# A change to a kernel

A Trainium2 kernel in raw Bass. Each change is traced through the code before it is run; then its result is given, and at the end why.

## The inputs

From the reference program:

~~~python
D_MODEL = 1024
BATCH = 1
SEQ = 256
DEPTH = 1
GRID_W = 64
CTX_LEN = 256
N_HEADS = 16
Q_RANK = 256
KV_RANK = 128
NOPE_DIM = 64
ROPE_DIM = 32
V_DIM = 64
ROPE_THETA = 10000.0
Q_BLOCK = 128
ATTN_SCALE = (NOPE_DIM + ROPE_DIM) ** -0.5
CONV_CH = D_MODEL
CONV_WIDTH = 31
CONV_HALF = CONV_WIDTH // 2
P_HEADS = 8
N_KEYS = 128
N_EXPERTS = N_KEYS * N_KEYS
P_DK = 256
P_TOPK = 16
P_CHUNK = 128
EPS = 1e-6
OFF_Q = 0
OFF_KV = Q_RANK
OFF_CONV = Q_RANK + KV_RANK + ROPE_DIM
OFF_GATE = OFF_CONV + 2 * CONV_CH
N_IN = OFF_GATE + 2 * D_MODEL
CHUNK = 64
QBLOCK = 128
SB_HEADS = 8
SB_HEAD_DIM = 64
SB_WIDTH = SB_HEADS * SB_HEAD_DIM
HG_HEADS = 8
HG_KDIM = 64
HG_VDIM = 64
HG_WIDTH = HG_HEADS * HG_KDIM
HG_VWIDTH = HG_HEADS * HG_VDIM
N_BRANCHES = 2
N_GROUPS = 4
EXPERTS_PER_GROUP = 4
N_EXPERTS_2 = N_GROUPS * EXPERTS_PER_GROUP
TOP_K_INNER = 2
D_EXPERT = 512
IN_COLS = 3 * SB_WIDTH + 2 * HG_WIDTH + 2 * HG_VWIDTH + N_BRANCHES * D_MODEL
_drawn_inputs = setup_inputs
def setup_inputs(seed=0):
    out = dict(first_inputs(seed))
    for name, value in second_inputs(seed + 1).items():
        if name != "x":
            out[name + "_2"] = value
    return out
def setup_inputs(seed=0):
    import zlib
    import numpy as np
    out = dict(_drawn_inputs(seed))
    spreads = {}
    factors = {'q_norm_g': 8.0,
     'kv_norm_g': 3.707,
     'conv_b': 2.738,
     'conv_ln_g': 2.699,
     'conv_ln_b': 5.574,
     'ln1_g_2': 3.234,
     'hg_norm_g_2': 15.208,
     'hg_lb_logits_2': 6.24,
     'b_router_expert_2': 59.312,
     'final_g_2': 7.487,
     'ln2_g_2': 8.0,
     'b_router_group_2': 8.0}
    for name, (base, spread) in spreads.items():
        noise = np.random.default_rng([zlib.crc32(name.encode()), seed]).standard_normal(out[name].shape)
        drawn = base * np.exp(spread * noise) if base else spread * noise
        out[name] = __import__('jax').numpy.asarray(drawn.astype(out[name].dtype))
    for name, factor in factors.items():
        out[name] = (out[name] * factor).astype(out[name].dtype)
    return out
~~~

## The kernel

This version passes the check below. Parts that the changes do not touch are left out, as marked.

~~~python
from contextlib import ExitStack
import numpy as np
import concourse.bass as bass
from concourse import mybir
F32 = mybir.dt.float32
I32 = mybir.dt.int32
U32 = mybir.dt.uint32
ALU = mybir.AluOpType
ACT = mybir.ActivationFunctionType
AX = mybir.AxisListType
P = 128
D = 1024
T = 256
TT = T // P
K = D // P
# ... lines 16 to 19 left out
HEADS, NOPE, ROPE, VD = 16, 64, 32, 64
Q_RANK, KV_RANK = 256, 128
ATTN_SCALE = (NOPE + ROPE) ** -0.5
TAPS = 31
# ... lines 24 to 27 left out
SBH, SBD = 8, 64
# ... lines 29 to 43 left out
NVEC = _at
STREAM, BLOCKS = {}, 0
# ... lines 46 to 51 left out
STATS = ["x", "ctx", "q", "kv", "mean", "var", "x1", "x2", "xb", "hg0", "hg1", "x3", "x4"]
# ... lines 53 to 79 left out
def tile_plan():
# ... lines 81 to 93 left out
    at = {}
# ... lines 95 to 116 left out
def build(nc, w, out):
    readers, TILE, ATT = tile_plan()
    order = attention_order()
    with ExitStack() as ctx:
        def sb(name, shape, dt=F32):
            return ctx.enter_context(nc.sbuf_tensor(name, shape, dt))
        def sem(name):
            return ctx.enter_context(nc.semaphore(name))
        ring = [sb(f"ring{i}", [P, SLOT]) for i in range(RING)]
        xT = sb("xT", [P, K, T])
        hT = sb("hT", [P, K, T])
        arena = sb("arena", [P, 32768])
        work = sb("work", [P, 2048])
        cst = sb("cst", [P, 642])
        vec = sb("vec", [P, NVEC])
        pick = sb("pick", [P, 3, T])
        mod = sb("mod", [P, 48, 2])
        cT = sb("cT", [P, K, 2])
        cS = sb("cS", [P, K, 2])
        gx = sb("gx", [P, 4, K])
# ... lines 137 to 141 left out
        ident, ones, iota = cst[:, 0:128], cst[:, 128:256], cst[:, 256:384]
        pick2 = cst[:, 640:642]
        rope_tab = cst[:, 384:640]
        def vcol(name, i=0, n=1):
            return vec[:, VEC[name][0] + i:VEC[name][0] + i + n]
# ... lines 147 to 156 left out
        hcT, sq, cxn, ctxT = ar(0, K, T), ar(2048, K, T), ar(4096, K, T), ar(6144, K, T)
# ... lines 158 to 185 left out
        conv_w = pick[:].rearrange("p a t -> p (a t)")[:, 0:K * TAPS]
        xn = ar(14336, K, T)
        csq = ar(12288, K, T)
# ... lines 189 to 197 left out
        sq2 = ar(2304, K, T)
# ... lines 199 to 226 left out
        def aux(i):
            return psY[:, 512 * i:512 * (i + 1)]
        w_loaded = [sem(f"w_loaded{i}") for i in range(RING)]
        w_used = sem("w_used")
        in_c, in_x, in_ctx, in_small = sem("in_c"), sem("in_x"), sem("in_ctx"), sem("in_small")
# ... lines 232 to 234 left out
        stat_ready, stat_used = sem("stat_ready"), sem("stat_used")
        sq_ready, inv_ready, rstd_ready = sem("sq_ready"), sem("inv_ready"), sem("rstd_ready")
        dve_step, act_step, pool_step = sem("dve_step"), sem("act_step"), sem("pool_step")
        c_silu = sem("c_silu")
# ... lines 239 to 245 stand in the diff
        csig_ready, glu_used = sem("csig_ready"), sem("glu_used")
        conv_ready, convc_ready, convn_ready = sem("conv_ready"), sem("convc_ready"), sem("convn_ready")
# ... lines 248 to 253 left out
        x_ready = sem("x_ready")
# ... lines 255 to 262 left out
        blk2 = {n: sem("r2_" + n) for n in ("qks", "vs", "qh", "sig", "ih", "gh", "gates")}
# ... lines 264 to 277 left out
        out_ready, stored = sem("out_ready"), sem("stored")
# ... lines 279 to 282 left out
        def _(sp):
# ... lines 284 to 302 left out
            for name, src in (("early_u", "early_u"), ("early_v", "early_v"), ("peer", "tables")):
                at, n = STREAM[name], w[src].shape[0]
                with sp.Fori(0, n // RING) as it:
                    for j in range(RING):
                        sp.wait_ge(w_used, it * RING + (at + j - RING + 1))
# ... lines 308 to 319 left out
            def expert_load(j, src):
                sp.dma_start(mslot[j][:, 0:SLOT], src).then_inc(m_loaded[j], 16)
# ... lines 322 to 328 stand in the diff
            turns = sp.value_load(rounds[0:1, 1:2], min_val=PAIRS, max_val=PAIRS * ROUNDS)
            with sp.Fori(1, turns) as n:
# ... lines 331 to 339 stand in the diff
                pe.wait_ge(w_loaded[idx % RING], 16 * (idx // RING + 1))
                return ring[idx % RING]
            def tile(n):
                if n >= 4:
# ... lines 344 to 351 stand in the diff
                return last
            def stat(name, lhs, parts, n=T, frees=0):
                i = STATS.index(name)
                if i >= 2:
                    pe.wait_ge(stat_used, i - 1)
# ... lines 357 to 367 stand in the diff
                    pe.wait_ge(mparts_copied, b - 1)
                ps = aux(2 + b % 2)
                for k in range(K):
                    at = 32 * (k % 4)
                    last = nc.tensor.matmul(ps[at:at + 2, :], cS[:, k, :], wt[:, k * 512:(k + 1) * 512],
                                            start=k < 4, stop=k >= 4)
                    if k == 0 and frees:
                        last.then_inc(w_used, frees)
                last.then_inc(mparts_ready, 1)
            def modulation_sums(n, b):
                ps = tile(n)
                for i in range(2):
                    pe.wait_ge(mparts_copied, b + i + 1)
                    for f in range(4):
                        at = 8 * i + 2 * f
                        last = group(ps[:, at:at + 2], [(mparts[:, i, f * P:(f + 1) * P], pick2)])
# ... lines 384 to 404 stand in the diff
            for kind, n in first_order():
                at = STREAM["glu_gate_mod2"]
                if kind == "part":
                    modulation(4 + n, at + 2 * n + 1, 1)
                elif kind == "mod2_":
                    modulation_sums(TILE[f"mod2_{n}"], 4 + 2 * n)
                else:
                    wt = use(at + 4 * (n // 2) + 2 * (kind == "gate"))
                    pair(TILE[f"{kind}{n}"], wt, 2 * (n % 2), hT, 1 - n % 2)
                if (kind, n) == ("glu", 1):
                    pe.wait_ge(sq_ready, 3)
                    stat("q", ones, chunks(sq[:, 0:2, :]))
                    pe.wait_ge(sq_ready, 4)
# ... lines 418 to 420 left out
            for m in range(8):
                ps = tile(TILE["q"] + m)
                group(ps[:, 0:T], proj(wt, 2 * m, cqn, 2048, 2), 1 if m == 0 else 0)
                group(ps[:, T:2 * T], proj(wt, 2 * m + 1, cqn, 2048, 2)).then_inc(tile_ready, 1)
            wt = use(STREAM["w_ukv"])
            pe.wait_ge(qkv_norm_ready, 3)
            for h in range(HEADS):
                ps = tile(TILE["k"] + h)
                group(ps[0:NOPE, :], [(wt[:, h * NOPE:(h + 1) * NOPE], ckvn)]).then_inc(tile_ready, 1)
# ... lines 430 to 437 left out
            for kind, n in order:
                if kind == "S":
                    h, t = divmod(n, TT)
                    ps = tile(ATT[kind, n])
                    group(ps[:, :], [(qT[0:96, h, t * P:(t + 1) * P], kT[0:96, h, :])]).then_inc(tile_ready, 1)
                elif kind == "T":
# ... lines 444 to 453 left out
                    if n == 6:
                        pe.wait_ge(sq_ready, 5)
                        stat("var", ones, chunks(sq))
                else:
                    ps = tile(ATT[kind, n])
                    pe.wait_ge(pt_copied, 2 * n + 2)
                    lo = VD * (n % 2)
# ... lines 461 to 464 left out
            for m in range(8):
                wa = use(STREAM["merge"] + 2 * (m // 4))
                ps = tile(TILE["merge"] + m)
                group(ps[:, 0:T], proj(wa, m % 4, attnT), 2 if m == 4 else 0)
                wc = use(STREAM["merge"] + 2 * (m // 4) + 1)
                group(ps[:, T:2 * T], proj(wc, m % 4, convz)).then_inc(tile_ready, 1)
            pe.wait_ge(merged_ready, 8)
# ... lines 472 to 483 stand in the diff
                t, g = divmod(n, 4)
                ps = tile(TILE["scores"] + n)
                for j in range(4):
                    hp = 4 * g + j
                    last = group(ps[:, j * P:(j + 1) * P],
# ... lines 489 to 494 left out
            with pe.Fori(0, EARLY // 12) as it:
                for j in range(6):
# ... lines 497 to 500 left out
                    for i in range(2):
                        at = (2 * (j % 2) + i) * D
# ... lines 503 to 538 left out
            with pe.Fori(0, EARLY // 12) as it:
                for j in range(12):
# ... lines 541 to 543 left out
                    for m in range(K):
# ... lines 545 to 548 left out
                        if j % 4 + m == 0:
                            last.then_inc(w_used, 1)
# ... lines 551 to 564 left out
            pe.wait_ge(gelu_done, MAIN)
            expert_u(last_slot, 1, 1, 1)
# ... lines 567 to 580 stand in the diff
                      frees).then_inc(tile_ready, 1)
            wt = use(STREAM["w_in2"] + 2)
# ... lines 583 to 585 left out
            pe.wait_ge(blk2["qks"], 4)
            for kind, n in second_order():
# ... lines 588 to 594 left out
                elif kind == "z":
                    lo, hp = SBD * (n % 2), n // 2
                    ps = tile(i)
                    group(ps[:, 0:T], [(ks[lo:lo + SBD, hp, 0:P], qs[lo:lo + SBD, hp, :])])
                    group(ps[:, T:3 * P], [(ks[lo:lo + SBD, hp, P:T], qs[lo:lo + SBD, hp, P:T])]).then_inc(tile_ready, 1)
# ... lines 600 to 607 left out
            at = TILE["hglev"]
            for level in range(8):
# ... lines 610 to 614 left out
                for i in range(4):
                    ps = tile(at)
                    at += 1
                    for j in range(4):
                        lo, hp, st = 64 * (i % 2), 2 * (i // 2) + j // 2, j % 2
# ... lines 620 to 625 left out
            for half in range(2):
                ps = tile(at)
                at += 1
                for j in range(4):
                    hp, lo = j, 64 * half
# ... lines 631 to 633 left out
            def values(n, v, s, hp):
                ps = tile(n)
                for j in range(2):
                    h, lo = 2 * hp + j, 64 * j
                    nc.tensor.matmul(ps[lo:lo + 64, 0:T], v[:, 0, h * 64:(h + 1) * 64], s[:, h, 0:T],
                                     start=True, stop=False)
                    last = nc.tensor.matmul(ps[lo:lo + 64, P:T], v[:, 1, h * 64:(h + 1) * 64], s[:, h, T:3 * P],
# ... lines 641 to 644 left out
                values(TILE["osb"] + hp, vs, sba, hp)
            pe.wait_ge(blk2["ih"], 2)
# ... lines 647 to 653 stand in the diff
            pe.wait_ge(ohg_ready, 1)
            wa, wc = use(STREAM["branch2"]), use(STREAM["branch2"] + 1)
            for m in range(8):
                ps = tile(TILE["merge2"] + m)
                group(ps[:, 0:T], proj(wa, m, ysb, D, 4), 1 if m == 0 else 0)
                group(ps[:, T:2 * T], proj(wc, m, ohg, D, 4)).then_inc(tile_ready, 1)
            pe.wait_ge(merged_ready, 16)
# ... lines 661 to 674 stand in the diff
                for j in range(4):
                    last = nc.tensor.transpose(ps[:, j * P:(j + 1) * P], hT[:, 4 * (n % 2) + j, t * P:(t + 1) * P],
# ... lines 677 to 680 left out
            group(ps[:, 0:NEXP], [(tri_lt, mask[:, 0, :])])
            group(ps[:, NEXP:2 * NEXP], [(ones, mask[:, 0, :]), (tri_lt, mask[:, 1, :])])
            group(ps[:, 2 * NEXP:3 * NEXP], [(ones, mask[:, 0, :]), (ones, mask[:, 1, :])]).then_inc(tile_ready, 1)
# ... lines 684 to 689 left out
            def gate_up(bank, side, wg, wu, frees):
                for k in range(K):
                    lhs = seated[:, k, 64 * side:64 * (side + 1)]
                    for lo, wt in ((0, wg), (64, wu)):
                        last = nc.tensor.matmul(psD[bank][lo:lo + 64, :], lhs, wt[:, k * 512:(k + 1) * 512],
                                                start=(k == 0), stop=(k == K - 1))
                        if k + lo == 0 and frees:
                            last.then_inc(m_used, frees)
                last.then_inc(gu_done, 1)
            def down(bank, side, wd, frees):
                for f in range(4):
                    for lo in (0, 64):
# ... lines 702 to 704 left out
                        if f + lo == 0:
                            last.then_inc(m_used, frees)
# ... lines 707 to 716 left out
            with pe.Fori(0, turns) as n:
# ... lines 718 to 745 left out
                for m in range(K):
                    last = nc.tensor.matmul(psY[:, m * T:(m + 1) * T], yrow[:, m * P:(m + 1) * P], hotT,
                                            start=False, stop=False, skip_group_check=True)
# ... lines 749 to 756 stand in the diff
            def seq(ins):
                step[0] += 1
                ins.then_inc(act_step, 1)
                act.wait_ge(act_step, step[0])
            def fn(dst, src, f, **kw):
                return nc.scalar.activation(dst, src, f, **kw)
            def flat(a):
                return a.rearrange("p a t -> p (a t)")
            def take(n):
# ... lines 766 to 801 stand in the diff
                ps = take(TILE["u0"] + 1 + i)
                fn(ckv[:, i * T:(i + 1) * T], ps[:, 0:T], ACT.Copy)
# ... lines 804 to 806 left out
            act.wait_ge(stat_ready, 1)
            square(flat(sq[:, 0:2, :]), flat(cq))
            square(flat(sq[:, 2:4, :]), ckv)
            for kind, m in first_order():
# ... lines 811 to 815 left out
                elif kind == "gate":
                    ps = take(TILE[f"gate{m}"])
                    fn(flat(gates[:, 2 * m:2 * m + 2, :]), ps[:, :], ACT.Sigmoid).then_inc(tile_free["act"], 1)
# ... lines 819 to 843 left out
            for n in range(n_units + 1):
# ... lines 845 to 855 left out
                if n == 4:
                    act.wait_ge(convc_ready, 1)
                    act.wait_ge(kr_spread, 2)
                    square(flat(sq), flat(convz))
                if n == 10:
                    root()
                if n == 16:
                    act.wait_ge(convn_ready, 1)
                if 16 <= n < 16 + K:
# ... lines 865 to 872 stand in the diff
                fn(flat(qpT[:, 2 * m:2 * m + 2, :]), ps[:, :], ACT.Copy).then_inc(tile_free["act"], 1)
            act.wait_ge(tile_free["act"], readers[:TILE["pq"] + 8].count("act"))
# ... lines 875 to 882 left out
            for n in range(EARLY // 2):
                act.wait_ge(early_done, n + 1)
                fn(flat(gate_all[:, 2 * n:2 * n + 2, :]), psD[n % 2][:, :], ACT.Gelu).then_inc(early_ready, 1)
# ... lines 886 to 893 left out
            def one_hot(it, h):
                b = one_b[:, h]
                act.wait_ge(b_diff, it * 2 + (h + 1))
                fn(b, b, ACT.Square).then_inc(b_square, 1)
# ... lines 898 to 914 left out
            with act.Fori(0, MAIN // 2) as it:
                for j in range(2):
# ... lines 917 to 933 stand in the diff
                dst = (qs if m < 2 else ks)[:, 2 * (m % 2):2 * (m % 2) + 2, :]
                fn(flat(dst), ps[:, :], ACT.Copy, scale=SBD ** -0.5 if m < 2 else 1.0).then_inc(tile_free["act"], 1)
            act.wait_ge(tile_free["act"], readers[:TILE["qks"] + 4].count("act"))
            act.sem_inc(blk2["qks"], 4)
# ... lines 938 to 941 left out
            for kind, n in second_order():
                i = TILE[f"{kind}{n}"]
                if kind == "p":
                    ps = take(i)
                    if n >= 8:
                        dst = flat(gates2[:, 2 * (n - 8):2 * (n - 8) + 2, :])
                    elif n // 2 == 2:
                        dst = ih[:, n % 2, :]
                    else:
                        d, j = places[n]
                        dst = flat(d[:, 2 * j:2 * j + 2, :])
                    fn(dst, ps[:, :], ACT.Copy).then_inc(tile_free["act"], 1)
# ... lines 954 to 965 left out
            fn(flat(fh), flat(fh), ACT.Sigmoid).then_inc(blk2["sig"], 1)
            fn(flat(gates2), flat(gates2), ACT.Sigmoid).then_inc(blk2["gates"], 1)
            fn(flat(qh), flat(qh), ACT.Silu).then_inc(blk2["qh"], 1)
            fn(flat(gh), flat(gh), ACT.Silu).then_inc(blk2["gh"], 1)
            act.sem_inc(blk2["ih"], 2)
            act.wait_ge(f_ready, 1)
            fn(flat(lf), flat(fh), ACT.Ln).then_inc(lf_ready, 1)
            for level in range(1, 9):
                act.wait_ge(dl_ready, level)
                fn(flat(El), flat(Dl), ACT.Exp).then_inc(el_ready, 1)
# ... lines 976 to 981 left out
            act.wait_ge(tile_free["act"], readers[:TILE["ohg"] + 4].count("act"))
            act.sem_inc(osb_ready, 4)
# ... lines 984 to 995 stand in the diff
            act.wait_ge(rmax, 1)
# ... lines 997 to 1001 left out
            def seated_out(half, count):
                act.wait_ge(seated_done, count)
                fn(flat(seated[:, 4 * half:4 * half + 4, :]), psD[0][:, :], ACT.Copy).then_inc(seated_ready, 1)
            seated_out(0, 1)
            seated_out(1, 2)
            with act.Fori(0, turns) as n:
# ... lines 1008 to 1012 left out
                fn(flat(hidT), psD[2][:, :], ACT.Copy).then_inc(hidT_ready, 1)
                seated_out(1, n * 2 + 4)
# ... lines 1015 to 1022 stand in the diff
            pool.wait_ge(rstd_ready, 2)
            r = wk(512, T).rearrange("p (a t) -> p a t", a=1).broadcast_to([P, K, T])
            nc.gpsimd.tensor_tensor(cxn, ctxT, r, ALU.mult).then_inc(pool_step, 1)
            pool.wait_ge(pool_step, 1)
            pool.wait_ge(gain_ready, 2)
            for k in range(K):
                last = nc.gpsimd.tensor_scalar(hcT[:, k, :], cxn[:, k, :], gx[:, 1, k:k + 1],
                                               mod[:, k, 1:2], ALU.mult, ALU.add)
            last.then_inc(ctx_norm_ready, 1)
            pool.wait_ge(krope_ready, 1)
            for j in range(2):
                src = krope[64:96, j * T:(j + 1) * T].rearrange("p (a t) -> p a t", a=1).broadcast_to([32, HEADS, T])
                nc.gpsimd.tensor_copy(kT[64:96, :, j * T:(j + 1) * T], src).then_inc(kr_spread, 1)
# ... lines 1036 to 1043 left out
        def _(dve):
            step = [0]
            def seq(ins):
                step[0] += 1
                ins.then_inc(dve_step, 1)
                dve.wait_ge(dve_step, step[0])
            def mark(ins):
                step[0] += 1
                ins.then_inc(dve_step, 1)
                return step[0]
# ... lines 1054 to 1056 left out
            tt, ts, stt = nc.vector.tensor_tensor, nc.vector.tensor_scalar, nc.vector.scalar_tensor_tensor
            def flat(a):
                return a.rearrange("p a t -> p (a t)")
# ... lines 1060 to 1062 left out
            def inverse(name, dim, n=T):
                i = STATS.index(name)
                dve.wait_ge(stat_ready, i + 1)
                if invs[0]:
                    dve.wait_ge(rstd_ready, invs[0])
                ts(wk(0, n), aux(i % 2)[:, 0:n], 1.0 / dim, EPS, ALU.mult, ALU.add).then_inc(stat_used, 1)
                dve.wait_ge(stat_used, i + 1)
                nc.vector.reciprocal(wk(0, n), wk(0, n)).then_inc(inv_ready, 1)
                invs[0] += 1
            def rstd(j, n=T):
# ... lines 1073 to 1079 stand in the diff
            dve.wait_ge(tile_free["act"], 2)
            seq(tt(mod[:, 0:16, :], mod[:, 0:16, :],
                   vcol("b_mod", 0, 16).rearrange("p (a b) -> p a b", b=1).broadcast_to([P, 16, 2]), ALU.add))
            for j in range(2):
# ... lines 1084 to 1095 stand in the diff
                ps = take(TILE[f"glu{m}"])
                y = ypad[:, m % 2, :]
# ... lines 1098 to 1102 left out
                s[0] = mark(ts(cacc[:, 0, :], y[:, 0:T], conv_w[:, m * TAPS:m * TAPS + 1], vcol("conv_b", m),
                               ALU.mult, ALU.add))
                s[1] = mark(ts(cacc[:, 1, :], y[:, 1:1 + T], conv_w[:, m * TAPS + 1:m * TAPS + 2], None, ALU.mult))
                for j in range(2, TAPS):
                    dve.wait_ge(dve_step, s[j % 2])
# ... lines 1108 to 1110 left out
                dve.wait_ge(dve_step, max(s))
# ... lines 1112 to 1117 left out
            for i in range(2):
                stt(cqn[:, i, :], cq[:, i, :], vcol("q_g", i), r, ALU.mult, ALU.mult).then_inc(qkv_norm_ready, 1)
            r = rstd(4, 2 * T)
            stt(ckvn, ckv, vcol("kv_g"), r, ALU.mult, ALU.mult).then_inc(qkv_norm_ready, 1)
# ... lines 1122 to 1134 left out
            def head_out(h):
                ps = take(ATT["O", h])
                lo = VD * (h % 2)
# ... lines 1138 to 1141 left out
            for n in range(n_units + 1):
                if n < n_units:
                    ps = take(ATT["S", n])
                    seq(nc.vector.tensor_reduce(row_max[:, n:n + 1], ps[:, :], AX.X, ALU.max))
                    ts(row_bias[:, n:n + 1], row_max[:, n:n + 1], -ATTN_SCALE, None, ALU.mult).then_inc(nbias, 1)
                if n:
# ... lines 1148 to 1150 left out
                    ts(Pb[:, i % 2, :], Pb[:, i % 2, :], row_inv[:, i:i + 1], None, ALU.mult).then_inc(p_ready, 1)
                if n >= 5 and n % 2:
                    head_out((n - 5) // 2)
                if n == 3:
                    dve.wait_ge(stat_ready, STATS.index("mean") + 1)
                    ts(wk(0, T), aux(STATS.index("mean") % 2)[:, 0:T], 1.0 / D, None, ALU.mult).then_inc(stat_used, 1)
                    dve.wait_ge(stat_used, STATS.index("mean") + 1)
# ... lines 1158 to 1165 left out
            def merge(first, g, pairs, dst):
                for m in range(8):
                    ps = take(first + m).rearrange("p (a t) -> p a t", a=2)
                    tt(pairs[:, m % 2], ps, g[:, m], ALU.mult).then_inc(tile_free["dve"], 1)
                    dve.wait_ge(tile_free["dve"], readers[:first + m + 1].count("dve"))
                    tt(dst[:, m, :], pairs[:, m % 2, 0, :], pairs[:, m % 2, 1, :], ALU.add).then_inc(merged_ready, 1)
            merge(TILE["merge"], gp, mpair, merged)
            for m in range(4):
                ps = take(TILE["out"] + m)
                for j in range(2):
                    k = 2 * m + j
                    stt(xT[:, k, :], ps[:, j * T:(j + 1) * T], mod[:, 16 + k, 0:1], xT[:, k, :],
# ... lines 1178 to 1194 stand in the diff
                mark(nc.vector.max_index(idx[:, 0:8], vals[:, 0:8], src))
                seq(nc.vector.match_replace(spare, vals[:, 0:8], src, NEG))
                seq(nc.vector.max(vals[:, 8:16], spare))
                mark(nc.vector.max_index(idx[:, 8:16], vals[:, 8:16], spare))
            iota16 = iota[:, 0:16].rearrange("p (a m) -> p a m", a=1).broadcast_to([P, PH * TOPK, TOPK])
            for t in range(TT):
                for hp in range(16):
                    top16(sc[:, t, hp, :], sc2[:, hp, :], sv[:, 16 * t + hp, :], si[:, 16 * t + hp, :])
                dve.wait_ge(dve_step, step[0])
# ... lines 1204 to 1210 left out
                dve.wait_ge(dve_step, last)
                for h in range(PH):
                    top16(cand[:, PH * t + h, :], cand2[:, h, :], best[:, PH * t + h, :], ci[:, PH * t + h, :])
                dve.wait_ge(dve_step, step[0])
# ... lines 1215 to 1270 left out
            dve.wait_ge(stat_used, STATS.index("x1") + 1)
# ... lines 1272 to 1281 left out
            for k in range(K):
                stt(xT[:, k, :], psY[:, k * T:(k + 1) * T], mod[:, 40 + k, 0:1], xT[:, k, :],
                    ALU.mult, ALU.add).then_inc(x_ready, 1)
            m0, d0, d1 = lbv[:, 0, :], lbv[:, 1, :], lbv[:, 2, :]
            seq(tt(m0, vcol("lb0", 0, 4), vcol("lb1", 0, 4), ALU.max))
            mark(tt(d0, vcol("lb0", 0, 4), m0, ALU.subtract))
            seq(tt(d1, vcol("lb1", 0, 4), m0, ALU.subtract))
# ... lines 1289 to 1298 stand in the diff
            seq(nc.vector.reciprocal(e1, e1))
            seq(tt(e0, e0, e1, ALU.mult))
            seq(ts(lbv[:, 5, :], e0, -1.0, 1.0, ALU.mult, ALU.add))
# ... lines 1302 to 1305 left out
            for kind, n in second_order():
                i = TILE.get(f"{kind}{n}")
                z = sbz[:, n % 2]
                if kind == "z":
# ... lines 1310 to 1312 left out
                    stt(z[:, 3, :], ps[:, 0:3 * P], 0.0, z[:, 1, :], ALU.max, ALU.add).then_inc(tile_free["dve"], 1)
                    dve.wait_ge(tile_free["dve"], readers[:i + 1].count("dve"))
                    tt(diagonal(z[:, 3, :]), diagonal(z[:, 3, :]), tri2, ALU.mult).then_inc(nk_ready, 1)
                elif kind == "l":
                    ps = take(i)
                    dve.wait_ge(dve_step, step[0])
# ... lines 1319 to 1333 left out
            at = TILE["hglev"]
# ... lines 1335 to 1372 left out
            for level in range(8):
# ... lines 1374 to 1376 left out
                for i in range(4):
                    ps = take(at).rearrange("p (h c q) -> p h c q", h=2, c=2)
                    h0 = 4 * (i // 2) + i % 2
                    dst = Sc[:, h0:h0 + 3:2, :].rearrange("p h (c q) -> p h c q", c=3)[:, :, 0:3:2, :]
# ... lines 1381 to 1389 left out
            for half in range(2):
                ps = take(at).rearrange("p (h q) -> p h q", h=4)
                nc.vector.tensor_copy(Sc[:, half:half + 7:2, P:T], ps).then_inc(tile_free["dve"], 1)
# ... lines 1393 to 1395 left out
            for hp in range(4):
                r = rstd(9 + hp // 2, 2 * T)[:, (hp % 2) * T:(hp % 2 + 1) * T]
                last = mark(stt(ohg[:, hp, :], ohg[:, hp, :], vcol("hg_g", hp), r, ALU.mult, ALU.mult))
            dve.wait_ge(dve_step, last)
            dve.wait_ge(blk2["gh"], 1)
            tt(flat(ohg), flat(ohg), flat(gh), ALU.mult).then_inc(ohg_ready, 1)
            dve.wait_ge(blk2["gates"], 1)
            merge(TILE["merge2"], gates2.rearrange("p (b m) t -> p m b t", b=2), mpair2, merged2)
            for m in range(4):
                ps = take(TILE["out2"] + m)
# ... lines 1406 to 1415 stand in the diff
            tt(lg, ps[:, 0:40].rearrange("p (t n) -> p t n", t=TT),
# ... lines 1417 to 1420 left out
            def first_best(src, top, hot, tmp):
                seq(nc.vector.tensor_reduce(top, src, AX.X, ALU.max))
                seq(tt(hot, src, top.rearrange("p (t a) -> p t a", a=1).broadcast_to([P, TT, 4]), ALU.is_equal))
# ... lines 1424 to 1512 left out
                nc.vector.tensor_copy(yrow[64:128, 512:D], psD[3][64:128, :]).then_inc(yrow_dve, 1)
# ... lines 1514 to 1520 stand in the diff
                stt(hT[:, k, :], xT[:, k, :], vcol("final_g2", k), r, ALU.mult, ALU.mult).then_inc(out_ready, 1)
# ... lines 1522 to 1526 left out
def constants():
# ... lines 1528 to 1531 left out
    axis, half, f = d // 16, d // 8 % 2, d % 8
# ... lines 1533 to 1537 left out
    cst = np.concatenate([np.eye(P), np.ones((P, P)), np.tile(p, (P, 1)), rope,
# ... lines 1539 to 1548 left out
def pack(i):
# ... lines 1550 to 1581 left out
    vec = np.concatenate([feat(v) for v in (
# ... lines 1583 to 1585 left out
    cst, cst2, lmask, reset = constants()
# ... lines 1587 to 1624 left out
~~~

## The check

Each version is built for the chip and then run in the instruction-level simulator with its race detector on. The run must end, and the outputs must be finite and agree with the reference within bounds. A version can fail by a data race, a semaphore race, a deadlock, NaN or inf, wrong values, a read of memory that it has not written, or a refusal by the build. The simulator fills memory that was never written with NaN and refuses most reads of bytes that still belong to an earlier tile.

## Change 1, to the kernel above

~~~diff
--- before.py
+++ after.py
@@ -239,7 +239,8 @@
         mparts_zero, mparts_ready, mparts_copied = sem("mparts_zero"), sem("mparts_ready"), sem("mparts_copied")
         gain_ready = sem("gain_ready")
         ctx_norm_ready = sem("ctx_norm_ready")
-        h_ready = sem("h_ready")
+        h_ready, h_part, sq_part = sem("h_ready"), sem("h_part"), sem("sq_part")
+        in_conv = sem("in_conv")
         u0_ready = sem("u0_ready")
         qkv_norm_ready = sem("qkv_norm_ready")
         krope_ready, kr_spread = sem("krope_ready"), sem("kr_spread")
@@ -322,7 +323,7 @@
             for j in range(3):
                 sp.wait_ge(w_used, MOE0 + j - RING + 1)
                 expert_load(j, w["experts"][j])
-            sp.wait_ge(x_ready, 25)
+            sp.wait_ge(x_ready, 32)
             for j in range(3, 6):
                 expert_load(j, w["experts"][j])
             sp.wait_ge(rounds_ready, 1)
@@ -331,9 +332,12 @@
                 for j in range(6):
                     sp.wait_ge(m_used, n * 6 + (used[j] - 6))
                     expert_load(j, w["experts"][bass.ds(n % PAIRS * 6 + j, 1)].rearrange("a p n -> (a p) n"))
-            sp.wait_ge(out_ready, K)
-            sp.dma_start(out, hT[:].rearrange("p k t -> p (k t)")).then_inc(stored, 16)
-            sp.wait_ge(stored, 16)
+            for half in range(2):
+                lo = half * K // 2
+                sp.wait_ge(out_ready, lo + K // 2)
+                sp.dma_start(out[:, lo * T:(lo + K // 2) * T],
+                             hT[:, lo:lo + K // 2, :].rearrange("p k t -> p (k t)")).then_inc(stored, 16)
+            sp.wait_ge(stored, 32)
         @block.tensor
         def _(pe):
             def use(idx):
@@ -344,8 +348,10 @@
                     who = readers[n - 4]
                     pe.wait_ge(tile_free[who], readers[:n - 3].count(who))
                 return psD[n % 4]
-            def group(dst, pairs, frees=0):
+            def group(dst, pairs, frees=0, after=None):
                 for i, (a, b) in enumerate(pairs):
+                    if after:
+                        pe.wait_ge(after[0], after[1] + i + 1)
                     last = nc.tensor.matmul(dst, a, b, start=(i == 0), stop=(i == len(pairs) - 1))
                     if i == 0 and frees:
                         last.then_inc(w_used, frees)
@@ -357,11 +363,18 @@
                 group(aux(i % 2)[:, 0:n], [(lhs, x) for x in parts], frees).then_inc(stat_ready, 1)
             def chunks(a):
                 return [a[:, k, :] for k in range(a.shape[1])]
-            pe.wait_ge(in_small, 48)
-            pe.wait_ge(sq_ready, 1)
-            stat("x", ones, chunks(sq))
-            pe.wait_ge(sq_ready, 2)
-            stat("ctx", ones, chunks(csq))
+            def stat_x(name, parts, nth, frees=0):
+                i = STATS.index(name)
+                pe.wait_ge(stat_used, i - 1)
+                if name == "x2":
+                    pe.wait_ge(x_ready, K + 4)
+                for k in range(K):
+                    if k % 2 == 0:
+                        pe.wait_ge(sq_part, 4 * nth + k // 2 + 1)
+                    last = nc.tensor.matmul(aux(i % 2)[:, 0:T], ones, parts[:, k, :], start=(k == 0), stop=(k == K - 1))
+                    if k == 0 and frees:
+                        last.then_inc(w_used, frees)
+                last.then_inc(stat_ready, 1)
             def modulation(b, idx, frees):
                 wt = use(idx)
                 if b >= 2:
@@ -384,21 +397,25 @@
                 last.then_inc(tile_ready, 1)
             def proj(wt, f, src, cols=512, parts=K, at=0):
                 return [(wt[:, k * cols + at + f * P:k * cols + at + (f + 1) * P], src[:, k, :]) for k in range(parts)]
-            def pair(n, wt, f, src, frees=0):
+            def pair(n, wt, f, src, frees=0, after=None):
                 ps = tile(n)
-                group(ps[:, 0:T], proj(wt, f, src), frees)
+                group(ps[:, 0:T], proj(wt, f, src), frees, after)
                 group(ps[:, T:2 * T], proj(wt, f + 1, src)).then_inc(tile_ready, 1)
             pe.wait_ge(c_silu, 1)
             pe.wait_ge(mparts_zero, 1)
             for b in range(2):
                 modulation(b, STREAM["mod1"] + b, b)
+            pe.wait_ge(in_small, 32)
+            pe.wait_ge(sq_ready, 1)
+            stat("x", ones, chunks(sq))
             modulation_sums(TILE["mod1_"], 0)
+            pe.wait_ge(sq_ready, 2)
+            stat("ctx", ones, chunks(csq))
             for b in range(2, 4):
                 modulation(b, STREAM["mod1"] + b, 1)
             modulation_sums(TILE["mod1_"] + 1, 2)
             wt = use(STREAM["w_in"])
-            pe.wait_ge(h_ready, 1)
-            pair(TILE["u0"], wt, 0, hT, 1)
+            pair(TILE["u0"], wt, 0, hT, 1, (h_ready, 0))
             pair(TILE["u0"] + 1, wt, 2, hT)
             pe.wait_ge(ctx_norm_ready, 1)
             pair(TILE["u0"] + 2, wt, 2, hcT)
@@ -472,12 +489,10 @@
             for m in range(4):
                 wt = use(STREAM["w_out"] + m // 2)
                 pair(TILE["out"] + m, wt, 2 * (m % 2), merged, {0: 2, 2: 1}.get(m, 0))
-            pe.wait_ge(sq_ready, 6)
-            stat("x1", ones, chunks(sq))
-            pe.wait_ge(h_ready, 2)
+            stat_x("x1", sq, 0)
             for m in range(8):
                 wt = use(STREAM["w_pq"] + m // 2)
-                pair(TILE["pq"] + m, wt, 2 * (m % 2), hT, 1 - m % 2)
+                pair(TILE["pq"] + m, wt, 2 * (m % 2), hT, 1 - m % 2, None if m else (h_part, 0))
             wt = use(STREAM["keys"])
             pe.wait_ge(qp_ready, 8)
             for n in range(8):
@@ -567,14 +582,11 @@
             for c in range(MAIN - 2, MAIN):
                 pe.wait_ge(wgt_done, c + 3)
                 expert_v(last_slot, c % 2, c % 2)
-            pe.wait_ge(sq_ready, 7)
-            stat("x2", ones, chunks(sq2), frees=1)
-            pe.wait_ge(sq_ready, 8)
-            stat("xb", ones, chunks(sq2))
-            pe.wait_ge(h_ready, 3)
+            stat_x("x2", sq2, 1, frees=1)
+            stat_x("xb", sq2, 2)
             for m in range(4):
                 wt = use(STREAM["w_in2"] + m // 2)
-                pair(TILE["qks"] + m, wt, 2 * (m % 2), hT, 1 if m == 2 else 0)
+                pair(TILE["qks"] + m, wt, 2 * (m % 2), hT, 1 if m == 2 else 0, None if m else (h_part, K))
             def by_token(n, wt, t, frees):
                 ps = tile(n)
                 group(ps[:, :], [(hT[:, k, t * P:(t + 1) * P], wt[:, k * 512:(k + 1) * 512]) for k in range(K)],
@@ -647,7 +659,7 @@
             pe.wait_ge(tile_free["dve"], readers[:TILE["hglev"] + 34].count("dve"))
             for hp in range(4):
                 values(TILE["ohg"] + hp, ih, Sc, hp)
-            pe.wait_ge(sq_ready, 9)
+            pe.wait_ge(sq_ready, 6)
             for i in range(2):
                 stat(f"hg{i}", blk64, [sq2[:, 2 * i:2 * i + 2, :].rearrange("p a t -> p (a t)")], 2 * T)
             pe.wait_ge(osb_ready, 4)
@@ -661,14 +673,13 @@
             for m in range(4):
                 wt = use(STREAM["w_out2"] + m // 2)
                 pair(TILE["out2"] + m, wt, 2 * (m % 2), merged2, {0: 2, 2: 1}.get(m, 0))
-            pe.wait_ge(sq_ready, 10)
-            stat("x3", ones, chunks(sq2), frees=1)
-            pe.wait_ge(h_ready, 4)
+            stat_x("x3", sq2, 3, frees=1)
             pe.wait_ge(in_router, 32)
             ps = tile(TILE["router"])
             for t in range(TT):
                 last = group(ps[:, 20 * t:20 * (t + 1)], [(hT[:, k, t * P:(t + 1) * P], w_router[:, k, :])
-                                                          for k in range(K)])
+                                                          for k in range(K)],
+                             after=None if t else (h_part, 2 * K))
             last.then_inc(tile_ready, 1)
             for n in range(4):
                 t, ps = n // 2, tile(TILE["hrow"] + n)
@@ -749,8 +760,7 @@
                     if m == 0:
                         last.then_inc(m_used, 1)
                 last.then_inc(scattered, 1)
-            pe.wait_ge(sq_ready, 11)
-            stat("x4", ones, chunks(sq2))
+            stat_x("x4", sq2, 4)
         @block.scalar
         def _(act):
             step = [0]
@@ -766,36 +776,43 @@
                 act.wait_ge(tile_ready, n + 1)
                 return psD[n % 4]
             act.dma_start(cT[:].rearrange("p a b -> p (a b)"), w["cT"]).then_inc(in_c, 16)
+            act.dma_start(cst[:], w["cst"]).then_inc(in_small, 16)
+            act.dma_start(vec[:], w["vec"]).then_inc(in_small, 16)
             act.dma_start(xT[:].rearrange("p a b -> p (a b)"), w["xT"]).then_inc(in_x, 16)
             act.dma_start(flat(ctxT), w["ctxT"]).then_inc(in_ctx, 16)
-            act.dma_start(cst[:], w["cst"]).then_inc(in_small, 16)
-            act.dma_start(vec[:], w["vec"]).then_inc(in_small, 16)
-            act.dma_start(conv_w, w["conv_w"]).then_inc(in_small, 16)
+            act.dma_start(conv_w, w["conv_w"]).then_inc(in_conv, 16)
             act.wait_ge(in_c, 16)
             fn(cS[:], cT[:], ACT.Silu).then_inc(c_silu, 1)
             def square(dst, src):
                 return fn(dst, src, ACT.Square).then_inc(sq_ready, 1)
+            def square_x(dst, before):
+                for k in range(0, K, 2):
+                    act.wait_ge(x_ready, before + k + 2)
+                    fn(flat(dst[:, k:k + 2, :]), xT[:, k:k + 2, :].rearrange("p a b -> p (a b)"),
+                       ACT.Square).then_inc(sq_part, 1)
             roots = [0]
             def root(n=T):
                 roots[0] += 1
                 act.wait_ge(inv_ready, roots[0])
                 fn(wk(512 + 512 * (roots[0] % 2), n), wk(0, n), ACT.Sqrt).then_inc(rstd_ready, 1)
-            act.wait_ge(in_x, 16)
-            square(flat(sq), xT[:].rearrange("p a b -> p (a b)"))
-            act.wait_ge(in_ctx, 16)
-            square(flat(csq), flat(ctxT))
-            root()
-            root()
             def modulation_parts(b):
                 act.wait_ge(mparts_ready, b + 1)
                 fn(mparts[:, b % 2, :], aux(2 + b % 2), ACT.Copy).then_inc(mparts_copied, 1)
             def modulation_out(n, b):
                 ps = take(n)
                 fn(flat(mod[:, 4 * b:4 * b + 8, :]), ps[:, 0:16], ACT.Copy).then_inc(tile_free["act"], 1)
-            for i in range(2):
-                modulation_parts(2 * i)
-                modulation_parts(2 * i + 1)
-                modulation_out(TILE["mod1_"] + i, 2 * i)
+            modulation_parts(0)
+            act.wait_ge(in_x, 16)
+            square(flat(sq), xT[:].rearrange("p a b -> p (a b)"))
+            modulation_parts(1)
+            act.wait_ge(in_ctx, 16)
+            square(flat(csq), flat(ctxT))
+            root()
+            modulation_out(TILE["mod1_"], 0)
+            root()
+            modulation_parts(2)
+            modulation_parts(3)
+            modulation_out(TILE["mod1_"] + 1, 2)
             ps = take(TILE["u0"])
             fn(flat(cq), ps[:, :], ACT.Copy).then_inc(tile_free["act"], 1)
             for i in range(2):
@@ -865,8 +882,7 @@
                     k = n - 16
                     fn(convz[:, k, :], convz[:, k, :], ACT.Silu, scale=vcol("ln_g", k),
                        bias=vcol("ln_b", k)).then_inc(conv_out, 1)
-            act.wait_ge(x_ready, 8)
-            square(flat(sq), xT[:].rearrange("p a b -> p (a b)"))
+            square_x(sq, 0)
             root()
             for m in range(8):
                 ps = take(TILE["pq"] + m)
@@ -917,17 +933,15 @@
                     act.wait_ge(u_done, it * 2 + (j + 1))
                     act.wait_ge(wgt_done, it * 2 + (j + 1))
                     fn(gel[:, j, :], psD[j][:, 0:T], ACT.Gelu).then_inc(gelu_done, 1)
-            act.wait_ge(x_ready, 16)
+            square_x(sq2, K)
             act.dma_start(arena[:, 0:896], w["lmask"].bitcast(F32)).then_inc(in_cst2, 16)
             act.dma_start(arena[:, 896:1280], w["cst2"]).then_inc(in_cst2, 16)
             act.dma_start(reset, w["reset"]).then_inc(in_cst2, 16)
-            square(flat(sq2), xT[:].rearrange("p a b -> p (a b)"))
             root()
             act.wait_ge(lb_ready, 1)
             fn(lbv[:, 3:5, :], lbv[:, 1:3, :], ACT.Exp).then_inc(lb_exp, 1)
-            act.wait_ge(x_ready, 17)
             act.wait_ge(stat_ready, STATS.index("x2") + 1)
-            square(flat(sq2), xT[:].rearrange("p a b -> p (a b)"))
+            square_x(sq2, 2 * K)
             root()
             for m in range(4):
                 ps = take(TILE["qks"] + m)
@@ -984,12 +998,11 @@
             square(flat(sq2[:, 0:4, :]), flat(ohg))
             root(2 * T)
             root(2 * T)
-            act.wait_ge(x_ready, 25)
             act.dma_start(w_router.rearrange("p a b -> p (a b)"), w["w_router"]).then_inc(in_router, 16)
             act.dma_start(b_router, w["b_router"].broadcast_to([P, 20])).then_inc(in_router, 16)
-            square(flat(sq2), xT[:].rearrange("p a b -> p (a b)"))
+            square_x(sq2, 3 * K)
             root()
-            act.wait_ge(h_ready, 4)
+            act.wait_ge(h_part, 3 * K)
             for n in range(4):
                 ps = take(TILE["hrow"] + n)
                 fn(hrow[:, n // 2, (n % 2) * 512:(n % 2 + 1) * 512], ps[:, :], ACT.Copy).then_inc(tile_free["act"], 1)
@@ -1015,8 +1028,7 @@
                 for side, bank in ((0, 1), (1, 3)):
                     act.wait_ge(down_done, n * 2 + (side + 1))
                     fn(yrow[64 * side:64 * (side + 1), 0:512], psD[bank][0:64, :], ACT.Copy).then_inc(yrow_act, 1)
-            act.wait_ge(x_ready, 33)
-            square(flat(sq2), xT[:].rearrange("p a b -> p (a b)"))
+            square_x(sq2, 4 * K)
             root()
         @block.gpsimd
         def _(pool):
@@ -1073,7 +1085,7 @@
                 dve.wait_ge(rstd_ready, j)
                 return wk(512 + 512 * (j % 2), n)
             nc.vector.memset(psY[:, 1024:2048], 0.0).then_inc(mparts_zero, 1)
-            dve.wait_ge(in_small, 48)
+            dve.wait_ge(in_small, 32)
             inverse("x", D)
             inverse("ctx", D)
             seq(tt(xn, xT[:], over(rstd(1), K), ALU.mult))
@@ -1084,12 +1096,12 @@
                 stt(gx[:, j, :], mod[:, SC1, j], 1.0, vcol("norm1_g", 0, K), ALU.add, ALU.mult).then_inc(gain_ready, 1)
             dve.wait_ge(gain_ready, 2)
             for k in range(K):
-                last = ts(hT[:, k, :], xn[:, k, :], gx[:, 0, k:k + 1], mod[:, k, 0:1], ALU.mult, ALU.add)
-            last.then_inc(h_ready, 1)
+                ts(hT[:, k, :], xn[:, k, :], gx[:, 0, k:k + 1], mod[:, k, 0:1], ALU.mult, ALU.add).then_inc(h_ready, 1)
             dve.wait_ge(tile_free["act"], 5)
             mark(tt(rt1[64:96, 0, 0:T], krope[64:96, 0:T], rope_tab[64:96, :], ALU.mult))
             seq(tt(rt1[64:96, 0, T:2 * T], krope[96:128, 0:T], rope_tab[96:128, :], ALU.mult))
             tt(krope[64:96, 0:T], rt1[64:96, 0, 0:T], rt1[64:96, 0, T:2 * T], ALU.add).then_inc(krope_ready, 1)
+            dve.wait_ge(in_conv, 16)
             dve.wait_ge(ctx_norm_ready, 1)
             seq(nc.vector.memset(flat(ypad), 0.0))
             for m in range(K):
@@ -1178,17 +1190,22 @@
                         ALU.mult, ALU.add).then_inc(x_ready, 1)
                 dve.wait_ge(x_ready, 2 * m + 2)
                 dve.sem_inc(tile_free["dve"], 1)
-            def normed(j, dst, gain, shift=None):
+            def normed(j, dst, gain, done, shift=None):
                 r = rstd(j)
-                for k in range(K):
-                    last = stt(dst[:, k, :], xT[:, k, :], gain(k), r, ALU.mult, ALU.mult)
-                    if shift is not None:
-                        seq(last)
-                        last = ts(dst[:, k, :], dst[:, k, :], shift(k), None, ALU.add)
-                return last
+                if shift is None:
+                    for k in range(K):
+                        stt(dst[:, k, :], xT[:, k, :], gain(k), r, ALU.mult, ALU.mult).then_inc(done, 1)
+                    return
+                at = []
+                for k in range(K + 1):
+                    if k < K:
+                        at.append(mark(stt(dst[:, k, :], xT[:, k, :], gain(k), r, ALU.mult, ALU.mult)))
+                    if k:
+                        dve.wait_ge(dve_step, at[k - 1])
+                        ts(dst[:, k - 1, :], dst[:, k - 1, :], shift(k - 1), None, ALU.add).then_inc(done, 1)
             seq(stt(gx[:, 2, :], mod[:, SC2, 0], 1.0, vcol("norm2_g", 0, K), ALU.add, ALU.mult))
             inverse("x1", D)
-            normed(6, hT, lambda k: gx[:, 2, k:k + 1], lambda k: mod[:, 24 + k, 0:1]).then_inc(h_ready, 1)
+            normed(6, hT, lambda k: gx[:, 2, k:k + 1], h_part, lambda k: mod[:, 24 + k, 0:1])
             dve.wait_ge(sc_ready, 1)
             def top16(src, spare, vals, idx):
                 seq(nc.vector.max(vals[:, 0:8], src))
@@ -1289,10 +1306,10 @@
             dve.sem_inc(lb_ready, 1)
             dve.wait_ge(x_ready, 16)
             inverse("x2", D)
-            normed(7, xT, lambda k: vcol("final_g", k)).then_inc(x_ready, 1)
-            dve.wait_ge(x_ready, 17)
+            normed(7, xT, lambda k: vcol("final_g", k), x_ready)
+            dve.wait_ge(x_ready, 3 * K)
             inverse("xb", D)
-            normed(8, hT, lambda k: vcol("ln1_g", k)).then_inc(h_ready, 1)
+            normed(8, hT, lambda k: vcol("ln1_g", k), h_part)
             dve.wait_ge(lb_exp, 1)
             e0, e1 = lbv[:, 3, :], lbv[:, 4, :]
             seq(tt(e1, e0, e1, ALU.add))
@@ -1406,10 +1423,10 @@
                 for j in range(2):
                     k = 2 * m + j
                     tt(xT[:, k, :], ps[:, j * T:(j + 1) * T], xT[:, k, :], ALU.add).then_inc(x_ready, 1)
-                dve.wait_ge(x_ready, 17 + 2 * m + 2)
+                dve.wait_ge(x_ready, 3 * K + 2 * m + 2)
                 dve.sem_inc(tile_free["dve"], 1)
             inverse("x3", D)
-            normed(11, hT, lambda k: vcol("ln2_g", k)).then_inc(h_ready, 1)
+            normed(11, hT, lambda k: vcol("ln2_g", k), h_part)
             dve.wait_ge(in_router, 32)
             ps = take(TILE["router"])
             lg = rt[:, 16:56].rearrange("p (t n) -> p t n", t=TT)
@@ -1514,7 +1531,7 @@
             dve.wait_ge(scattered, turns)
             for k in range(K):
                 tt(xT[:, k, :], psY[:, k * T:(k + 1) * T], xT[:, k, :], ALU.add).then_inc(x_ready, 1)
-            dve.wait_ge(x_ready, 33)
+            dve.wait_ge(x_ready, 5 * K)
             inverse("x4", D)
             r = rstd(12)
             for k in range(K):
~~~

### Trace

1. The hunks in order.
   - Semaphores: `h_part`, `sq_part` and `in_conv` are added.
   - SP: the expert load waits `x_ready` 32, was 25. The output store is split in two halves.
   - PE helpers: `group`/`pair` get `after`, and `stat_x` is new (PSUM `aux(i % 2)`).
   - PE start: `stat("x")` and `stat("ctx")` move among the modulation groups, and `in_small` is 32.
   - PE later: x1, x2, xb, x3 and x4 use `stat_x`, and hT readers wait on `h_ready`/`h_part` per chunk. The hg stats wait `sq_ready` 6.
   - ACT: DMAs are reordered, `conv_w` goes on `in_conv`, `square_x` works in pairs, and the start is interleaved. The router DMAs lose `x_ready` 25.
   - DVE: `normed` signals per chunk, `h_ready` counts per chunk, and waits become 3K, 3K+2m+2 and 5K.

2. `x_ready` arithmetic, K = 8. The "out" loop gives 1..8, and the psY add after the peer layer gives 9..16. `normed(7, xT, ..., x_ready)` now gives 17..24, out2 gives 25..32, and the last add gives 33..40. The waits follow: `3 * K` = 24 before `inverse("xb")`, `3 * K + 2 * m + 2` = 26, 28, 30, 32, `5 * K` = 40, SP 32. `square_x` waits before+2..before+8: 2..8, 10..16, 18..24, 26..32, 34..40. All agree, and DVE alone makes every printed increment.

3. `sq_part` gives four per call. The calls are x1, x2, xb, x3, x4, so nth = 0..4, and the PE waits `4 * nth + k // 2 + 1`. First 1,2,3,4; middle (xb) 9..12; last 17..20. `sq_ready` keeps x=1, ctx=2, q=3, kv=4, var=5, hg=6, and the hg wait is now 6. These match.

4. `h_ready` now counts 1..8 once, and `pair(TILE["u0"], ..., (h_ready, 0))` waits 1..8 in its first group; the second group follows on the same queue. `h_part` runs 1..8 (normed 6), 9..16 (normed 8), 17..24 (normed 11). Bases 0, K and 2K agree, as does ACT's `3 * K`. `after=None if t else (h_part, 2 * K)` covers all chunks at t = 0 before t = 1.

5. Does the shifted `normed` expose a half-made chunk? At k = 1 the stt for chunk 1 is issued, then `dve.wait_ge(dve_step, at[0])`, then the shift of chunk 0 increments `done`. At k = 8 only chunk 7 is shifted, after `at[7]`. The increment sits on the second write, so PE sees only the final chunk. The Trainium skill's page on VectorE says the DRAIN does not make a same-engine read after write safe; the explicit `dve_step` wait supplies the order here.

6. PSUM banks in `stat_x`. `aux(i)` is 512 fp32 of psY, one bank. x2 is index 7, hence bank 1, which the DVE add reads for k = 2 and 3. Can PE write it during that read? `pe.wait_ge(x_ready, K + 4)` = 12 means k = 0..3 are done, and DVE goes on with banks 2 and 3. x4 is index 12, bank 0, read by k = 0 and 1; PE first waits `sq_part` 17, which ACT gives only after `x_ready` 34, so those two reads are over. The Trainium skill's page on PSUM makes a matmul write beside a VectorE read in one bank × quadrant a collision; the banks differ at each moment. `start` clears bits over bank 0 only after its data was read. xb, x1 and x3 follow `stat_used` i-1 as `stat` does.

7. Start sequence, checked for a cycle. PE: modulation 0 and 1 need `c_silu`, `mparts_zero` and weights. ACT: `modulation_parts(0)` needs `mparts_ready` 1, then square x, `modulation_parts(1)`, square ctx, `root()`. PE meanwhile does `stat("x")` at `sq_ready` 1, then `modulation_sums` 0 needing `mparts_copied` 1 and 2; both are issued by ACT before its first root. DVE inverts x, ACT root 1 ends, and `modulation_out` gets tile 0. PE does `stat("ctx")`, DVE `inverse("ctx")` with `rstd_ready` 1, ACT root 2. Then PE's modulation 2 needs `mparts_copied` 1 and modulation 3 needs 2; both hold. No cycle.

8. Is `mparts` slot 0 overwritten while sums 0 reads it? `modulation_parts(2)` follows `modulation_out(TILE["mod1_"], 0)`, whose `take` waits for the sums' `tile_ready`. That closes it. `pick2` and `ones` lie in cst: `pe.wait_ge(in_small, 32)` precedes both, and 32 needs both DMAs in full. Modulation itself reads cS and ring only.

9. `conv_w` now has `in_conv`; its printed reads are the DVE tap loop after `dve.wait_ge(in_conv, 16)`. DVE's first use of vec follows `in_small` 32. ACT's vec reads come after `convn_ready`. ctxT and xT reach pool and DVE through the sq → stat → rstd chain.

10. Earlier squares: what else uses their destination? For x2, `square_x(sq2, K)` starts at 10 rather than 16; the DVE adds still running touch psY, mod and xT, not the arena. The arena DMAs stay after the wait for 16. xb keeps `stat_ready` of x2 before it overwrites sq2. For x4, all scatters are over.

11. For x1 and x3 the squares start while PE still multiplies `merged` (m = 1..3) or `merged2`. Would `sq` (arena 2048..4095) or `sq2` (2304..4351) overlap those? The lines placing `merged` and `merged2` are left out; no overlap is shown.

12. The router DMAs now go out after the two hg roots, without `x_ready` 25. They write `w_router` and `b_router`, while merge2 and out2 are still to run. The placement of `w_router` is left out as well. The x2 site keeps its DMAs behind the wait for 16, while this site leaves them in front; that fits a prefetch into unshared bytes, but no printed line proves it. Readers wait `in_router` 32.

13. In-place `normed(7, xT)`: ACT's x2 squares read xT earlier, ordered through PE's `stat_ready` into `inverse("x2")`. `square_x(sq2, 2 * K)` reads pairs already rewritten. PE never reads xT here.

14. Store: `half * K // 2` gives 0 and 4; waits `out_ready` 4 and 8; columns 0..1023 and 1024..2047. DVE writes only chunks 4..7 while half 0 leaves. `stored` 32 requires both in full.

15. Weighing: every printed count, bank and cycle closes. The riskiest new access seen in full is the x2 statistic into psY bank 1, closed by `pe.wait_ge(x_ready, K + 4)`. What remains is a possible race at unseen addresses: the early router DMA first, then the early x1/x3 squares. The forecast is a pass, with a data race as the main alternative.

Verdict before the run: it passes the check (chance of passing: 66 in 100).

### Result

The version passed the check.

## Why change 1 passed

A near version deadlocked:

~~~text
DeadlockException: Deadlock detected!
simulate(): machine quiescent with 53 timeline(s) still parked — deadlock:
  core 0 I-3476: parked on SemWait { wait: SyncWait { sync_type: semaphore, id: 116, ant_name: Some("inv_ready"), wait_mode: sem_ge_imm, wait_value: Some(2), wait_reg: None }, receive_overhead_ns: 8 }
  core 0 I-383: parked on SemWait { wait: SyncWait { sync_type: semaphore, id: 124, ant_name: Some("mparts_copied"), wait_mode: sem_ge_imm, wait_value: Some(1), wait_reg: None }, receive_overhead_ns: 29 }
[cut]
~~~

From that version to this one (the hunks that bear on the fault; 3 others are left out):

~~~diff
--- before.py
+++ after.py
@@ -795,10 +796,4 @@
                 act.wait_ge(inv_ready, roots[0])
                 fn(wk(512 + 512 * (roots[0] % 2), n), wk(0, n), ACT.Sqrt).then_inc(rstd_ready, 1)
-            act.wait_ge(in_x, 16)
-            square(flat(sq), xT[:].rearrange("p a b -> p (a b)"))
-            act.wait_ge(in_ctx, 16)
-            square(flat(csq), flat(ctxT))
-            root()
-            root()
             def modulation_parts(b):
                 act.wait_ge(mparts_ready, b + 1)
@@ -807,8 +802,16 @@
                 ps = take(n)
                 fn(flat(mod[:, 4 * b:4 * b + 8, :]), ps[:, 0:16], ACT.Copy).then_inc(tile_free["act"], 1)
-            for i in range(2):
-                modulation_parts(2 * i)
-                modulation_parts(2 * i + 1)
-                modulation_out(TILE["mod1_"] + i, 2 * i)
+            modulation_parts(0)
+            act.wait_ge(in_x, 16)
+            square(flat(sq), xT[:].rearrange("p a b -> p (a b)"))
+            modulation_parts(1)
+            act.wait_ge(in_ctx, 16)
+            square(flat(csq), flat(ctxT))
+            root()
+            modulation_out(TILE["mod1_"], 0)
+            root()
+            modulation_parts(2)
+            modulation_parts(3)
+            modulation_out(TILE["mod1_"] + 1, 2)
             ps = take(TILE["u0"])
             fn(flat(cq), ps[:, :], ACT.Copy).then_inc(tile_free["act"], 1)
~~~

The place that could most easily have broken is the start, where the tensor queue now places work between the first two statistics. It issues `stat("x", ...)`, then `modulation_sums(TILE["mod1_"], 0)`, which waits `mparts_copied` 1 and 2, and only then `stat("ctx", ...)`.

In the near version ACT ran both squares and both `root()` calls before any `modulation_parts`. Its second root waited `inv_ready` 2. That needs `inverse("ctx", D)`, hence the ctx statistic, which sat behind the tensor queue's wait on `mparts_copied` 1. That count comes from `modulation_parts(0)`, which sat behind the root on ACT. The message shows both ends: `inv_ready` with value 2 and `mparts_copied` with value 1. Matching them to these two queues is likely, since the ids name no engine.

The passing order issues `modulation_parts(0)` and `modulation_parts(1)` before the first `root()`. `mparts_copied` reaches 2, the sums finish, `stat("ctx", ...)` runs, and the second root is met. `modulation_out(TILE["mod1_"], 0)` may stand between the roots because the sums wait only for the two copies.

The deciding rule comes from the code: each queue takes its waits in order, so two queues whose waits each precede the other's increment stop for ever.

The trace in hindsight. The forecast was right. Step 7 decided it: it walked both queues and found `mparts_copied` 1 and 2 issued "before its first root", the order whose absence stopped the near version. 

Steps 11 and 12 rested on left-out lines: the places of `merged`, `merged2` and `w_router`. The pass settles both doubts for the simulated run, where the race detector reported nothing; on a chip they are not run. Step 15 called the x2 statistic the riskiest access, while the near version broke at the start sequence closed in step 7. Its message says nothing about the x2 bank.

To carry over. When a change moves one queue's work between two statistics that another queue's `root()` calls wait on, walk both queues together and check that each wait's increment is issued ahead of any wait that depends on it.
